# A change to a kernel

A Trainium2 kernel in Tile. Each change is traced through the code before it is run; then its result is given, and at the end why.

## The inputs

From the reference program:

~~~python
D_MODEL = 1024
BATCH = 1
SEQ = 256
DEPTH = 2
GRID_W = 64
NORM_EPS = 1e-6
NA_HEADS = 8
NA_HEAD_DIM = 64
NA_WIDTH = NA_HEADS * NA_HEAD_DIM
NA_KH_MAX = 8
NA_KW = 16
SSD_D_INNER = D_MODEL
SSD_HEAD_DIM = 64
SSD_HEADS = SSD_D_INNER // SSD_HEAD_DIM
SSD_GROUPS = 4
SSD_STATE = 128
SSD_CONV = 4
SSD_CHUNK = 128
SSD_CONV_DIM = SSD_D_INNER + 2 * SSD_GROUPS * SSD_STATE
DT_MIN = 0.001
DT_MAX = 0.1
EVEN_SPLITS = [NA_WIDTH, 2 * NA_WIDTH, 3 * NA_WIDTH,
               3 * NA_WIDTH + SSD_D_INNER,
               3 * NA_WIDTH + SSD_D_INNER + SSD_CONV_DIM]
EVEN_IN_WIDTH = 3 * NA_WIDTH + SSD_D_INNER + SSD_CONV_DIM + 2 * SSD_HEADS
EVEN_MIX_WIDTH = NA_WIDTH + SSD_D_INNER
GQA_HEADS = 16
GQA_KV_HEADS = 4
GQA_HEAD_DIM = 64
GQA_Q_WIDTH = GQA_HEADS * GQA_HEAD_DIM
GQA_KV_WIDTH = GQA_KV_HEADS * GQA_HEAD_DIM
ODD_IN_WIDTH = GQA_Q_WIDTH + 2 * GQA_KV_WIDTH
ROPE_THETA = 10000.0
Q_BLOCK = 128
FFN_HIDDEN = -(-8 * D_MODEL // (3 * 256)) * 256
N_ODD = DEPTH // 2
def setup_inputs(seed=0):
    out = dict(first_inputs(seed))
    for name, value in second_inputs(seed + 1).items():
        if name != "x":
            out[name + "_2"] = value
    return out
def setup_inputs(seed=0):
    import zlib
    import numpy as np
    out = dict(_drawn_inputs(seed))
    spreads = {}
    factors = {'na_q_norm': 8.0,
     'na_k_norm': 8.0,
     'na_rel_bias': 8.0,
     'ssd_conv_b': 4.103,
     'ssd_D': 6.524,
     'ssd_out_norm': 3.158,
     'odd_mix_norm': 8.0,
     'gqa_q_norm': 8.0,
     'gqa_k_norm': 8.0,
     'ffn_norm': 2.9,
     'g_attn_grp_2': 21.872,
     'g_pool_grp_2': 22.448,
     'g_ple_2': 20.202,
     'g_mix_pre_2': 8.0,
     'pool_scale_2': 8.0,
     'g_mix_post_2': 8.0,
     'g_ffn_pre_2': 8.0,
     'g_ffn_post_2': 8.0}
    for name, (base, spread) in spreads.items():
        noise = np.random.default_rng([zlib.crc32(name.encode()), seed]).standard_normal(out[name].shape)
        drawn = base * np.exp(spread * noise) if base else spread * noise
        out[name] = __import__('jax').numpy.asarray(drawn.astype(out[name].dtype))
    for name, factor in factors.items():
        out[name] = (out[name] * factor).astype(out[name].dtype)
    return out
~~~

## The kernel

This version passes the check below. Parts that the changes do not touch are left out, as marked.

~~~python
import math
from contextlib import ExitStack
import concourse.bass as bass
import concourse.tile as tile
from concourse import mybir
from concourse._compat import with_exitstack
F32 = mybir.dt.float32
F32R = mybir.dt.float32r
I32 = mybir.dt.int32
AF = mybir.ActivationFunctionType
ALU = mybir.AluOpType
AX = mybir.AxisListType
PSUM = bass.MemoryType.PSUM
P = 128
D = 1024
T = 256
NT = 2
KD = 8
FF = 2816
FC = 11
FK = 22
EPS = 1e-6
NEG = -1.0e30
PV = {}
# ... lines 25 to 32 left out
NPV = _o
BV = {}
# ... lines 35 to 38 left out
NBV = _o
CV = {}
_o = 0
for _n, _w in (
    ("ident", 128), ("ones", 128), ("up", 128), ("lo", 128), ("sgt", 128), ("slt", 128),
    ("namask", 256), ("causal", 256), ("cos", 128), ("sin", 128),
):
    CV[_n] = (_o, _o + _w)
    _o += _w
NCV = _o
@with_exitstack
def model_kernel(ctx, tc, a, out, stop=None):
    nc = tc.nc
    vec, act, pe, gp = nc.vector, nc.scalar, nc.tensor, nc.gpsimd
    cpool = ctx.enter_context(tc.tile_pool(name="cpool", bufs=1))
    wraw = ctx.enter_context(tc.tile_pool(name="wraw", bufs=3))
    wsp = ctx.enter_context(tc.tile_pool(name="wsp", bufs=6))
    sm = ctx.enter_context(tc.tile_pool(name="sm", bufs=2))
    ps = ctx.enter_context(tc.tile_pool(name="ps", bufs=4, space=PSUM))
    x = [cpool.tile([P, D], F32, tag=f"x{t}", name=f"x{t}") for t in range(NT)]
    pv = cpool.tile([P, NPV], F32, tag="pv", name="pv")
    cst = cpool.tile([P, NCV], F32, tag="cst", name="cst")
    bv = cpool.tile([P, NBV], F32, tag="bv", name="bv")
    def pcol(name, i):
        o = PV[name][0] + i
        return pv[:, o:o + 1]
    def cc(name):
        return cst[:, CV[name][0]:CV[name][1]]
    def brow(name):
        return bv[:, BV[name][0]:BV[name][1]]
    ident = cc("ident")
    mhalf = cpool.tile([P, 16], F32, tag="mhalf", name="mhalf")
    gp.memset(mhalf, -0.5)
    def acc_tile(nm):
        return ps.tile([P, 512], F32, tag="acc", name=nm, bufs=4)
    def sc_tile(nm):
        return ps.tile([P, 512], F32, tag="sc", name=nm, bufs=2)
    def tp_tile(nm):
        return ps.tile([P, 512], F32, tag="tp", name=nm, bufs=2)
    def wload(src, k0, kn, nm, cols=512):
        raw = wraw.tile([P, 4, 512], F32, tag="raw", name=f"raw_{nm}_{k0}")
        nc.sync.dma_start(raw[:, 0:kn, 0:cols], src[:, k0:k0 + kn, :])
        res = []
        for i in range(0, kn, 2):
            n = min(2, kn - i)
            wh = wsp.tile([P, 2, 512], F32R, tag="wh", name=f"wh_{nm}_{k0 + i}")
            wl = wsp.tile([P, 2, 512], F32R, tag="wl", name=f"wl_{nm}_{k0 + i}")
            act.copy(wh[:, 0:n, 0:cols], raw[:, i:i + n, 0:cols])
            vec.tensor_tensor(out=wl[:, 0:n, 0:cols], in0=raw[:, i:i + n, 0:cols],
                              in1=wh[:, 0:n, 0:cols].bitcast(F32), op=ALU.subtract)
            for j in range(n):
                res.append((wh[:, j, 0:cols], wl[:, j, 0:cols]))
        return res
    def mm3(acc, x2, w2, start, stop):
        pe.matmul(acc, lhsT=x2[0], rhs=w2[0], start=start, stop=False)
        pe.matmul(acc, lhsT=x2[0], rhs=w2[1], start=False, stop=False)
        pe.matmul(acc, lhsT=x2[1], rhs=w2[0], start=False, stop=stop)
    def run(gen, n=None):
        while n is None or n > 0:
            try:
                next(gen)
            except StopIteration:
                return
            if n is not None:
                n -= 1
    def gemm(src, K, xf, done, nm, touter=0, kfirst=0, klast=None, accs=None, cols=512, pre=None):
        klast = K if klast is None else klast
        if accs is None:
            accs = [acc_tile(f"acc_{nm}_{t}") for t in range(NT)]
        pend = []
        for k0 in range(kfirst, klast, 4):
            kn = min(4, klast - k0)
            ws = pre if pre is not None and k0 == 0 else wload(src, k0, kn, nm, cols)
            for i in range(kn):
                k = k0 + i
                if klast == K and k >= K - touter:
                    pend.append((k, ws[i]))
                    continue
                for t in range(NT):
                    mm3(accs[t][:, 0:cols], xf(k, t), ws[i], k == 0, k == K - 1)
                if k == K - 1:
                    for t in range(NT):
                        done(t, accs[t])
                yield
        if pend:
            for t in range(NT):
                for k, w in pend:
                    mm3(accs[t][:, 0:cols], xf(k, t), w, k == 0, k == K - 1)
                done(t, accs[t])
                yield
    def gp_rms(ss_ap, n, width, nm):
        ms = sm.tile([P, n], F32, tag="gms", name=f"ms_{nm}", bufs=4)
        r = sm.tile([P, n], F32, tag="gr", name=f"r_{nm}", bufs=8)
        gp.tensor_scalar(out=ms, in0=ss_ap, scalar1=1.0 / width, scalar2=EPS, op0=ALU.mult, op1=ALU.add)
        gp.tensor_tensor(out=r, in0=ms, in1=mhalf[:, 0:n], op=ALU.pow)
        return r
    def sqsum(src, acc_ap, nm):
        j = sm.tile([P, 512], F32, tag="junk", name=f"junk_{nm}", bufs=1)
        act.activation(j[:, 0:src.shape[-1]], src, AF.Square, accum_out=acc_ap)
    def softplus(v, n, nm):
        nv = sm.tile([P, n], F32, tag="sp0", name=f"sp0_{nm}", bufs=1)
        e = sm.tile([P, n], F32, tag="sp1", name=f"sp1_{nm}", bufs=1)
        z = sm.tile([P, n], F32, tag="sp2", name=f"sp2_{nm}", bufs=1)
        q = sm.tile([P, n], F32, tag="sp3", name=f"sp3_{nm}", bufs=1)
        z2 = sm.tile([P, n], F32, tag="sp4", name=f"sp4_{nm}", bufs=1)
        vec.scalar_tensor_tensor(out=nv, in0=v, scalar=-1.0, in1=v, op0=ALU.mult, op1=ALU.min)
        act.activation(e, nv, AF.Exp)
        vec.tensor_scalar(out=z, in0=e, scalar1=2.0, scalar2=None, op0=ALU.add)
        vec.reciprocal(out=z, in_=z)
        vec.tensor_tensor(out=z, in0=z, in1=e, op=ALU.mult)
        vec.tensor_tensor(out=z2, in0=z, in1=z, op=ALU.mult)
        vec.tensor_scalar(out=q, in0=z2, scalar1=1.0 / 17.0, scalar2=None, op0=ALU.mult)
        for d in (15, 13, 11, 9, 7, 5, 3):
            vec.scalar_tensor_tensor(out=q, in0=q, scalar=1.0 / d, in1=z2, op0=ALU.add, op1=ALU.mult)
        vec.scalar_tensor_tensor(out=q, in0=q, scalar=1.0, in1=z, op0=ALU.add, op1=ALU.mult)
        vec.tensor_scalar(out=z2, in0=v, scalar1=0.0, scalar2=None, op0=ALU.max)
        vec.scalar_tensor_tensor(out=q, in0=q, scalar=2.0, in1=z2, op0=ALU.mult, op1=ALU.add)
        return q
    def split_T(src, t, dst, kbase, gname, g0, nm, n=4):
        tp = tp_tile(f"tp_{nm}")
        for j in range(n):
            pe.transpose(tp[:, j * P:(j + 1) * P], src[:, j * P:(j + 1) * P], ident)
        if gname is None:
            h = dst[0][:, t, kbase:kbase + n, :]
            l = dst[1][:, t, kbase:kbase + n, :]
            tv = tp[:, 0:n * P].rearrange("p (k c) -> p k c", k=n)
            act.copy(h, tv)
            vec.tensor_tensor(out=l, in0=tv, in1=h.bitcast(F32), op=ALU.subtract)
            return
        for j in range(n):
            tv = tp[:, j * P:(j + 1) * P]
            h = dst[0][:, t, kbase + j, :]
            l = dst[1][:, t, kbase + j, :]
            g = pcol(gname, g0 + j)
# ... lines 173 to 175 left out
    def xT_alloc(nm):
        return tuple(cpool.tile([P, NT, KD, P], F32R, tag=f"xT{s}", name=f"xT{s}_{nm}") for s in "hl")
    def xT_acc(xT):
        return lambda k, t: (xT[0][:, t, k, :], xT[1][:, t, k, :])
    class Prep:
        def __init__(self, gname, nm):
            self.g, self.nm = gname, nm
            self.xT = xT_alloc(nm)
            self.ss = [sm.tile([P, 2], F32, tag=f"ss{t}", name=f"ss{t}_{nm}") for t in range(NT)]
            self.r = [None, None]
            self.cnt = [0, 0]
        def half(self, n, t):
            xh = x[t][:, n * 512:(n + 1) * 512]
            split_T(xh, t, self.xT, 4 * n, self.g, 4 * n, f"{self.nm}_{n}_{t}")
            sqsum(xh, self.ss[t][:, n:n + 1], f"{self.nm}_{n}_{t}")
            self.cnt[t] += 1
            if self.cnt[t] == 2:
                s = sm.tile([P, 1], F32, tag="sst", name=f"sst_{self.nm}_{t}")
                gp.tensor_tensor(out=s, in0=self.ss[t][:, 0:1], in1=self.ss[t][:, 1:2], op=ALU.add)
                self.r[t] = gp_rms(s, 1, D, f"{self.nm}_{t}")
    def resid(n, t, acc):
        xh = x[t][:, n * 512:(n + 1) * 512]
        vec.tensor_tensor(out=xh, in0=acc, in1=xh, op=ALU.add)
    def ffn_up(pool, src, xT, r, nm, touter0=0):
        hT = []
        for c in range(FC):
            hh = pool.tile([P, NT, 2, P], F32R, tag=f"hh{c}", name=f"hh{c}_{nm}")
            hl = pool.tile([P, NT, 2, P], F32R, tag=f"hl{c}", name=f"hl{c}_{nm}")
            hT.append((hh, hl))
        rh, rc = [], []
        for t in range(NT):
            u = sm.tile([P, 1], F32, tag="rh", name=f"rh_{nm}_{t}", bufs=4)
            v = sm.tile([P, 1], F32, tag="rc", name=f"rc_{nm}_{t}", bufs=4)
            gp.tensor_scalar(out=u, in0=r[t], scalar1=0.5, scalar2=None, op0=ALU.mult)
            gp.tensor_tensor(out=v, in0=u, in1=r[t], op=ALU.mult)
            rh.append(u)
            rc.append(v)
        for c in range(FC):
            hids = [None, None]
            def done(t, acc, c=c, hids=hids):
                th = pool.tile([P, 256], F32, tag="th", name=f"th_{nm}_{c}_{t}", bufs=2)
                tg = pool.tile([P, 256], F32, tag="tg", name=f"tg_{nm}_{c}_{t}", bufs=2)
                hid = pool.tile([P, 256], F32, tag="hid", name=f"hid_{nm}_{c}_{t}", bufs=3)
                act.activation(th, acc[:, 0:256], AF.Tanh, scale=rh[t])
                vec.scalar_tensor_tensor(out=tg, in0=th, scalar=1.0, in1=acc[:, 0:256],
                                         op0=ALU.add, op1=ALU.mult)
                vec.scalar_tensor_tensor(out=hid, in0=acc[:, 256:512], scalar=rc[t], in1=tg,
                                         op0=ALU.mult, op1=ALU.mult)
                hids[t] = hid
                if t == 1:
                    tp = tp_tile(f"tph_{nm}_{c}")
                    tv = tp.rearrange("p (t k c) -> p t k c", t=2, k=2)
                    for tt in range(NT):
                        for j in range(2):
                            pe.transpose(tv[:, tt, j, :], hids[tt][:, j * P:(j + 1) * P], ident)
                    act.copy(hT[c][0], tv)
                    vec.tensor_tensor(out=hT[c][1], in0=tv, in1=hT[c][0].bitcast(F32), op=ALU.subtract)
            run(gemm(src[c], KD, xT_acc(xT), done, f"{nm}u{c}", touter=touter0 if c == 0 else 0))
        return lambda k, t: (hT[k // 2][0][:, t, k % 2, :], hT[k // 2][1][:, t, k % 2, :])
    def attn_unit(pool, nm, qk, nk, bias, vf, oap, after=None):
        KT = nk // P
        n = 2 * KT
        st = {}
        def scores():
            sc = sc_tile(f"sc_{nm}")
            sv = sc[:, 0:2 * nk].rearrange("p (h k) -> p h k", h=2)
            for h in range(2):
                qk(h, sv[:, h, :])
            p = pool.tile([P, 512], F32, tag="sp", name=f"p_{nm}", bufs=3)
            pvw = p[:, 0:2 * nk].rearrange("p (h k) -> p h k", h=2)
            src = sv
            if bias is not None:
                vec.tensor_tensor(out=pvw, in0=sv, in1=bias(), op=ALU.add)
                src = pvw
            mx = sm.tile([P, 2], F32, tag="mx", name=f"mx_{nm}", bufs=4)
            su = sm.tile([P, 2], F32, tag="su", name=f"su_{nm}", bufs=4)
            vec.tensor_reduce(out=mx, in_=src, axis=AX.X, op=ALU.max, negate=True)
            for h in range(2):
                act.activation(pvw[:, h, :], src[:, h, :], AF.Exp, bias=mx[:, h:h + 1],
                               accum_out=su[:, h:h + 1])
            vec.reciprocal(out=su, in_=su)
            st.update(p=p, su=su)
        def transposes():
            tp = tp_tile(f"pt_{nm}")
            for i in range(n):
                pe.transpose(tp[:, i * P:(i + 1) * P], st["p"][:, i * P:(i + 1) * P], ident)
            pT = pool.tile([P, 512], F32, tag="pT", name=f"pT_{nm}", bufs=2)
            act.copy(pT[:, 0:n * P], tp[:, 0:n * P])
            st["pT"] = pT
        def values():
            o = tp_tile(f"o_{nm}")
            ov = o[:, 0:128].rearrange("p (h d) -> p h d", h=2)
            for h in range(2):
                for kt in range(KT):
                    i = h * KT + kt
                    pe.matmul(ov[:, h, :], lhsT=st["pT"][:, i * P:(i + 1) * P], rhs=vf(h, kt),
                              start=kt == 0, stop=kt == KT - 1)
            vec.tensor_tensor(out=oap, in0=ov, in1=st["su"].unsqueeze(2).to_broadcast([P, 2, 64]), op=ALU.mult)
            if after is not None:
                after()
        return scores, transposes, values
    def pipeline(units, dist):
        for slot in range(len(units) + dist[-1]):
            for j, d in enumerate(dist):
                if 0 <= slot - d < len(units):
                    units[slot - d][j]()
            yield
    def weave(main, other, plan):
        for n in plan:
            run(main, 1)
            run(other, n)
        run(main)
        run(other)
    with ExitStack() as ph:
        E = ph.enter_context(tc.tile_pool(name="E", bufs=1))
        h0 = cpool.tile([P, KD, T], F32R, tag="xTh", name="h0")
        l0 = cpool.tile([P, KD, T], F32R, tag="xTl", name="l0")
        nc.sync.dma_start(pv, a["pvec"])
        warm = sm.tile([P, 1], F32, tag="warm", name="warm", bufs=1)
        act.activation(warm, mhalf[:, 0:1], AF.Exp)
        xts = [E.tile([P, 4, T], F32, tag="xs", name=f"xt{i}", bufs=2) for i in range(2)]
        ws_q = []
        for i in range(4):
            nc.sync.dma_start(xts[i // 2][:, 2 * (i % 2):2 * (i % 2) + 2], a["xT"][:, 2 * i:2 * i + 2])
            if i < 2:
                ws_q += wload(a["w_qkz"][0], 2 * i, 2, "e0")
            for k in (2 * i, 2 * i + 1):
                xt = xts[k // 4][:, k % 4, :]
                g = pcol("g_even", k)
                vec.tensor_scalar(out=h0[:, k, :], in0=xt, scalar1=g, scalar2=None, op0=ALU.mult)
                vec.scalar_tensor_tensor(out=l0[:, k, :], in0=xt, scalar=g,
                                         in1=h0[:, k, :].bitcast(F32), op0=ALU.mult, op1=ALU.subtract)
        def x0(k, t):
            return (h0[:, k, t * P:(t + 1) * P], l0[:, k, t * P:(t + 1) * P])
        for t in range(NT):
            nc.sync.dma_start(x[t], a["x"][t])
        nc.sync.dma_start(cst, a["consts"])
        nc.sync.dma_start(bv, a["bvec"].partition_broadcast(P))
        ss = sm.tile([P, 2], F32, tag="ss0", name="ss_in")
        rbc = E.tile([P, T], F32, tag="rbc", name="rbc")
        rps = sc_tile("rps")
        r0, rh0 = [], []
        for t in range(NT):
            j = E.tile([P, D], F32, tag="cb3", name=f"xj{t}", bufs=3)
            act.activation(j, x[t], AF.Square, accum_out=ss[:, t:t + 1])
            r = gp_rms(ss[:, t:t + 1], 1, D, f"in{t}")
            r0.append(r)
            u = sm.tile([P, 1], F32, tag="rh0", name=f"rh0_{t}")
            gp.tensor_scalar(out=u, in0=r, scalar1=0.5, scalar2=None, op0=ALU.mult)
            rh0.append(u)
            dg = E.tile([P, P], F32, tag="cy", name=f"dg{t}", bufs=2)
            vec.tensor_scalar(out=dg, in0=ident, scalar1=r, scalar2=None, op0=ALU.mult)
            pe.matmul(rps[:, t * P:(t + 1) * P], lhsT=cc("ones"), rhs=dg, start=True, stop=True)
        act.copy(rbc, rps[:, 0:T])
        cw = sm.tile([P, 64], F32, tag="cw", name="cw", bufs=1)
        cb = sm.tile([P, 16], F32, tag="cb", name="cb", bufs=1)
        gp.tensor_scalar(out=cw, in0=pv[:, PV["conv_w"][0]:PV["conv_w"][1]], scalar1=0.5, scalar2=None, op0=ALU.mult)
        gp.tensor_scalar(out=cb, in0=pv[:, PV["conv_b"][0]:PV["conv_b"][1]], scalar1=0.5, scalar2=None, op0=ALU.mult)
        xpads = []
        for i in range(3):
            xp = E.tile([P, 260], F32, tag=f"xp{i}", name=f"xp{i}")
            gp.memset(xp[:, 0:2], 0.0)
            gp.memset(xp[:, 258:260], 0.0)
            xpads.append(xp)
        bc = [E.tile([P, 2, T], F32, tag="bc", name=f"bc{i}", bufs=4) for i in range(4)]
        xs = [E.tile([P, D], F32, tag="xs", name=f"xs{t}", bufs=2) for t in range(NT)]
        def xbc_chunk(c):
            accs = [acc_tile(f"xbc{c}_{j}") for j in range(4)]
            for k0 in range(0, KD, 4):
                ws = wload(a["w_xbc"][c], k0, 4, f"xbc{c}")
                for i in range(4):
                    k = k0 + i
                    wh, wl = ws[i]
                    for j in range(4):
                        cs = slice(j * P, (j + 1) * P)
                        d = accs[j][:, 0:T]
                        pe.matmul(d, lhsT=wh[:, cs], rhs=h0[:, k, :], start=k == 0, stop=False)
                        pe.matmul(d, lhsT=wh[:, cs], rhs=l0[:, k, :], start=False, stop=False)
                        pe.matmul(d, lhsT=wl[:, cs], rhs=h0[:, k, :], start=False, stop=k == KD - 1)
                    if k < KD - 1:
                        yield
            sT = []
            for j in range(4):
                ch = c * 4 + j
                xp = xpads[j % 3]
                vec.tensor_tensor(out=xp[:, 2:258], in0=accs[j][:, 0:T], in1=rbc, op=ALU.mult)
                y = E.tile([P, T], F32, tag="cy", name=f"cy{ch}", bufs=2)
                act.activation(y, xp[:, 0:T], AF.Identity, scale=cw[:, ch:ch + 1], bias=cb[:, ch:ch + 1])
                for k in range(1, 4):
                    vec.scalar_tensor_tensor(out=y, in0=xp[:, k:k + T], scalar=cw[:, k * 16 + ch:k * 16 + ch + 1],
                                             in1=y, op0=ALU.mult, op1=ALU.add)
                th = E.tile([P, T], F32, tag="cth", name=f"cth{ch}", bufs=2)
                act.activation(th, y, AF.Tanh)
                if c >= 2:
                    dst = bc[(c - 2) * 2 + j // 2][:, j % 2, :]
                else:
                    dst = E.tile([P, T], F32, tag="xsT", name=f"xsT{ch}", bufs=4)
                    sT.append(dst)
                vec.scalar_tensor_tensor(out=dst, in0=th, scalar=1.0, in1=y, op0=ALU.add, op1=ALU.mult)
            if c < 2:
                for t in range(NT):
                    tp = tp_tile(f"txs{c}_{t}")
                    for j in range(4):
                        pe.transpose(tp[:, j * P:(j + 1) * P], sT[j][:, t * P:(t + 1) * P], ident)
                    act.copy(xs[t][:, c * 512:(c + 1) * 512], tp)
            yield
        qkv = [[E.tile([P, 512], F32, tag="q2", name=f"qkv{c}_{t}", bufs=6) for t in range(NT)] for c in range(3)]
        def done_qk(c):
            def done(t, acc):
                s = qkv[c][t]
                act.activation(s, acc, AF.Copy, scale=r0[t])
                j = E.tile([P, 512], F32, tag="sp", name=f"qj{c}_{t}", bufs=3)
                act.activation(j, s, AF.Square)
                s8 = sm.tile([P, 8], F32, tag="s8", name=f"s8_{c}_{t}")
                vec.tensor_reduce(out=s8, in_=j.rearrange("p (h d) -> p h d", h=8), axis=AX.X, op=ALU.add)
                r8 = gp_rms(s8, 8, 64, f"qk{c}_{t}")
                sv = s.rearrange("p (h d) -> p h d", h=8)
                gp.tensor_tensor(out=sv, in0=sv, in1=r8.unsqueeze(2).to_broadcast([P, 8, 64]), op=ALU.mult)
            return done
        dv = sm.tile([P, NT, 2, 16], F32, tag="dv", name="dv", bufs=1)
        def done_v(i):
            def done(t, acc):
                act.activation(qkv[2][t][:, i * 256:(i + 1) * 256], acc[:, 0:256], AF.Copy, scale=r0[t])
                vec.scalar_tensor_tensor(out=dv[:, t, i, :], in0=acc[:, 256:272], scalar=r0[t],
                                         in1=brow("dt_bias")[:, i * 16:(i + 1) * 16], op0=ALU.mult, op1=ALU.add)
            return done
        qkT = []
        gq8 = sm.tile([P, 1], F32, tag="gq8", name="gq8", bufs=1)
        gp.tensor_scalar(out=gq8, in0=pcol("na_q", 0), scalar1=0.125, scalar2=None, op0=ALU.mult)
        def qk_T(c):
            halves = []
            for i in range(2):
                qt = E.tile([P, 2, T], F32, tag="y2", name=f"qkT{c}_{i}", bufs=4)
                tp = tp_tile(f"tqk{c}_{i}")
                tv = tp.rearrange("p (j t c) -> p j t c", j=2, t=2)
                for t in range(NT):
                    for j in range(2):
                        pe.transpose(tv[:, j, t, :], qkv[c][t][:, (2 * i + j) * P:(2 * i + j + 1) * P], ident)
                act.activation(qt, tp.rearrange("p (j s) -> p j s", j=2), AF.Copy,
                               scale=gq8 if c == 0 else pcol("na_k", 0))
                halves.append(qt)
            qkT.append(halves)
        run(gemm(a["w_qkz"][0], KD, x0, done_qk(0), "e0", pre=ws_q))
        run(xbc_chunk(2))
        run(gemm(a["w_qkz"][1], KD, x0, done_qk(1), "e1"))
        qk_T(0)
        run(xbc_chunk(3))
        run(gemm(a["w_vdt"][0], KD, x0, done_v(0), "ev0", cols=272))
        run(gemm(a["w_vdt"][1], KD, x0, done_v(1), "ev1", cols=272))
        qk_T(1)
        dtv = softplus(dv.rearrange("p t d h -> p (t d h)"), NT * 32, "dt").rearrange("p (t d h) -> p t d h", t=2, d=2)
        eA = sm.tile([P, 32], F32, tag="eA", name="eA", bufs=1)
        act.activation(eA, brow("A_log"), AF.Exp)
        av = sm.tile([P, NT, 2, 16], F32, tag="av", name="av", bufs=1)
# ... lines 430 to 435 left out
        eac = sm.tile([P, 4, 16], F32, tag="eac", name="eac", bufs=1)
        act.activation(eac, cps[:, 0:64].rearrange("p (i h) -> p i h", i=4), AF.Exp)
        ea = {1: eac[:, 0, :], 0: eac[:, 2, :]}
        wde = sm.tile([P, 2, 16], F32, tag="wde", name="wde", bufs=1)
        vec.tensor_tensor(out=wde[:, 0, :], in0=eac[:, 1, :], in1=dtv[:, 0, 0, :], op=ALU.mult)
        vec.tensor_tensor(out=wde[:, 1, :], in0=eac[:, 3, :], in1=dtv[:, 1, 1, :], op=ALU.mult)
        nao = [E.tile([P, 512], F32, tag=f"nao{t}", name=f"nao{t}") for t in range(NT)]
        mA = tuple(E.tile([P, NT, 4, P], F32R, tag=f"mA{s}", name=f"mA{s}") for s in "hl")
        def na_unit(t, pr):
            i, e = pr // 2, pr % 2
            def bias():
                b = E.tile([P, 2, T], F32, tag="am", name=f"nab{t}_{pr}", bufs=4)
                nc.sync.dma_start(b, a["na_bias"][t, pr])
                gp.tensor_tensor(out=b, in0=b, in1=cc("namask").unsqueeze(1).to_broadcast([P, 2, T]), op=ALU.add)
                return b
            def qk(h, acc):
                s = slice(e * 64, (e + 1) * 64)
                pe.matmul(acc, lhsT=qkT[0][i][s, h, t * P:(t + 1) * P], rhs=qkT[1][i][s, h, :], start=True, stop=True)
# ... lines 454 to 462 left out
        cbd = E.tile([P, NT, 4, P], F32, tag="cb3", name="cbd", bufs=3)
        cbo = E.tile([P, NT, 4, P], F32, tag="cb3", name="cbo", bufs=3)
        for s in range(NT):
            for gp2 in range(2):
# ... lines 467 to 471 left out
                gs = slice(2 * gp2, 2 * gp2 + 2)
                act.copy(cbd[:, s, gs, :], sv[:, :, s * P:(s + 1) * P])
                act.copy(cbo[:, s, gs, :], sv[:, :, (1 - s) * P:(2 - s) * P])
        ysb, ops, mB = {}, {}, []
        def ssd_unit(t, g):
# ... lines 477 to 482 left out
            def decays():
                sc = tp_tile(f"seg{t}_{g}")
                for d in range(2):
                    am = E.tile([P, 4, P], F32, tag="am", name=f"am{t}_{g}_{d}", bufs=4)
# ... lines 487 to 490 left out
                dw = E.tile([P, 4, P], F32, tag="q2", name=f"dw{t}_{g}", bufs=6)
# ... lines 492 to 497 left out
                m = E.tile([P, 4, P], F32, tag="sp", name=f"m{t}_{g}", bufs=3)
# ... lines 499 to 501 left out
                if gi == 0:
                    we = E.tile([P, 8, 64], F32, tag="q2", name=f"xe_{t}_{hf}", bufs=6)
                    gp.tensor_tensor(out=we, in0=xs[so][:, cs].rearrange("p (h d) -> p h d", h=8),
                                     in1=wde[:, so, hs].unsqueeze(2).to_broadcast([P, 8, 64]), op=ALU.mult)
                    xD = E.tile([P, 8, 64], F32, tag="bc", name=f"xD_{t}_{hf}", bufs=4)
# ... lines 507 to 510 left out
            def products():
# ... lines 512 to 522 left out
                if gi == 1:
                    y = E.tile([P, 8, 64], F32, tag="y2", name=f"y_{t}_{hf}", bufs=4)
# ... lines 525 to 532 left out
        def done_z(c):
            def done(t, acc):
                zh = E.tile([P, 512], F32, tag="bc", name=f"zh{c}_{t}", bufs=4)
                tz = E.tile([P, 512], F32, tag="pT", name=f"tz{c}_{t}", bufs=2)
                act.activation(zh, acc, AF.Copy, scale=rh0[t])
                act.activation(tz, acc, AF.Tanh, scale=rh0[t])
                vec.scalar_tensor_tensor(out=zh, in0=tz, scalar=1.0, in1=zh, op0=ALU.add, op1=ALU.mult)
                zg[t, c] = zh
                gate(t, c)
            return done
        def gate(t, c):
# ... lines 544 to 547 left out
            s2 = sm.tile([P, 2], F32, tag="s2", name=f"s2_{c}_{t}")
# ... lines 549 to 554 left out
            if len(mB) == c:
                mB.append((E.tile([P, NT, 4, P], F32R, tag="mBh0", name=f"mBh{c}") if c == 0 else
                           E.tile([P, NT, 4, P], F32R, tag="xs", name=f"mBh{c}", bufs=2),
                           E.tile([P, NT, 4, P], F32R, tag="cb3", name=f"mBl{c}", bufs=3)))
# ... lines 559 to 561 left out
        def zgen():
            for c in range(2):
                yield from gemm(a["w_qkz"][2 + c], KD, x0, done_z(c), f"z{c}")
        weave(ssd, zgen(), [2] * 8)
        mixs = [mA, mB[0], mB[1]]
        def mixf(k, t):
            m = mixs[k // 4]
            return (m[0][:, t, k % 4, :], m[1][:, t, k % 4, :])
# ... lines 570 to 573 left out
                def done(t, acc, n=n):
                    resid(n, t, acc)
                    prep.half(n, t)
                run(gemm(a["w_out_e"][n], 12, mixf, done, f"eo{n}", kfirst=k0, klast=k1, accs=accs[n]))
    def dump():
        for t in range(NT):
            nc.sync.dma_start(out[t], x[t])
    if stop == 1:
        return dump()
    def w2_plain(src, hf, gname, nm):
        prep = Prep(gname, nm)
        for n in range(2):
            def done(t, acc, n=n):
                resid(n, t, acc)
                prep.half(n, t)
            run(gemm(src[n], FK, hf, done, f"{nm}d{n}"))
        return prep
    with tc.tile_pool(name="F0", bufs=1) as F:
# ... lines 592 to 595 left out
    with tc.tile_pool(name="O", bufs=1) as O:
        tabs = {}
        for nm in ("gq", "gk"):
            g = brow(nm)
            if nm == "gq":
                gs = O.tile([P, 64], F32, tag="gs", name="gs")
                gp.tensor_scalar(out=gs, in0=g, scalar1=0.125, scalar2=None, op0=ALU.mult)
                g = gs
            C = O.tile([P, NT, 64], F32, tag=f"C{nm}", name=f"C{nm}")
            S = O.tile([P, NT, 64], F32, tag=f"S{nm}", name=f"S{nm}")
            gp.tensor_tensor(out=C, in0=cc("cos").rearrange("p (t d) -> p t d", t=2),
                             in1=g.unsqueeze(1).to_broadcast([P, NT, 64]), op=ALU.mult)
            sv = cc("sin").rearrange("p (t d) -> p t d", t=2)
            for t in range(NT):
                for e in range(2):
                    gp.tensor_tensor(out=S[:, t, e::2], in0=sv[:, t, e::2], in1=g[:, 1 - e::2], op=ALU.mult)
            tabs[nm] = (C, S)
        def rope(src, nh, t, tab, nm):
            C, S = tabs[tab]
            j = O.tile([P, 512], F32, tag="rj", name=f"rj_{nm}", bufs=1)
            jv = j[:, 0:nh * 64].rearrange("p (h d) -> p h d", h=nh)
            act.activation(jv, src, AF.Square)
            s8 = sm.tile([P, nh], F32, tag="s8", name=f"s8_{nm}")
            vec.tensor_reduce(out=s8, in_=jv, axis=AX.X, op=ALU.add)
            r8 = gp_rms(s8, nh, 64, nm)
            q = O.tile([P, 512], F32, tag="rq", name=f"rq_{nm}", bufs=2)
            qv = q[:, 0:nh * 64].rearrange("p (h d) -> p h d", h=nh)
            tm = O.tile([P, 512], F32, tag="rt", name=f"rt_{nm}", bufs=2)
            tv = tm[:, 0:nh * 64].rearrange("p (h d) -> p h d", h=nh)
            gp.tensor_tensor(out=qv, in0=src, in1=C[:, t, :].unsqueeze(1).to_broadcast([P, nh, 64]), op=ALU.mult)
            for e in range(2):
                vec.tensor_tensor(out=tv[:, :, e::2], in0=src[:, :, 1 - e::2],
                                  in1=S[:, t, e::2].unsqueeze(1).to_broadcast([P, nh, 32]), op=ALU.mult)
            vec.tensor_tensor(out=qv, in0=qv, in1=tv, op=ALU.add)
            return q, qv, r8.unsqueeze(2).to_broadcast([P, nh, 64])
        kT = O.tile([P, 4, T], F32, tag="kT", name="kT")
        vv = [None, None]
        rr = prep.r
        xf = xT_acc(prep.xT)
        def done_kv(t, acc):
            ks = O.tile([P, 512], F32, tag="q2", name=f"kv{t}", bufs=4)
            act.activation(ks, acc, AF.Copy, scale=rr[t])
            vv[t] = ks
            kd = O.tile([P, 4, 2, 64], F32, tag="kd", name=f"kd{t}", bufs=2)
            q, qv, r8 = rope(ks[:, 0:256].rearrange("p (h d) -> p h d", h=4), 4, t, "gk", f"k{t}")
            for e in range(2):
                vec.tensor_tensor(out=kd[:, :, e, :], in0=qv, in1=r8, op=ALU.mult)
            tp = tp_tile(f"tk{t}")
            for g in range(4):
                pe.transpose(tp[:, g * P:(g + 1) * P], kd[:, g, :, :].rearrange("p e d -> p (e d)"), ident)
            act.copy(kT[:, :, t * P:(t + 1) * P], tp.rearrange("p (g s) -> p g s", g=4))
        qT = [O.tile([P, NT, 4, P], F32, tag=f"qT{c}", name=f"qT{c}") for c in range(2)]
        def done_q(c):
            def done(t, acc):
                qs = O.tile([P, 512], F32, tag="q2", name=f"q{c}_{t}", bufs=4)
                act.activation(qs, acc, AF.Copy, scale=rr[t])
                q, qv, r8 = rope(qs.rearrange("p (h d) -> p h d", h=8), 8, t, "gq", f"q{c}_{t}")
                vec.tensor_tensor(out=qv, in0=qv, in1=r8, op=ALU.mult)
                tp = tp_tile(f"tq{c}_{t}")
                for j in range(4):
                    pe.transpose(tp[:, j * P:(j + 1) * P], q[:, j * P:(j + 1) * P], ident)
                act.copy(qT[c][:, t, :, :], tp.rearrange("p (j s) -> p j s", j=4))
            return done
        ot = [O.tile([P, D], F32, tag=f"ot{t}", name=f"ot{t}") for t in range(NT)]
        mo = tuple(O.tile([P, NT, KD, P], F32R, tag=f"mo{s}", name=f"mo{s}") for s in "hl")
        def ga_unit(c, t, pr):
            i, e = pr // 2, pr % 2
            def qk(h, acc):
                s = slice(e * 64, (e + 1) * 64)
                pe.matmul(acc, lhsT=qT[c][s, t, 2 * (i % 2) + h, :], rhs=kT[s, i, :], start=True, stop=True)
            return attn_unit(O, f"ga{t}_{pr}", qk, T, None,
                             lambda h, kt: vv[kt][:, 256 + i * 64:256 + (i + 1) * 64],
                             ot[t].rearrange("p (j e d) -> p j e d", e=2, d=64)[:, 2 * i:2 * i + 2, e, :],
                             after=(lambda: split_T(ot[t][:, c * 512:(c + 1) * 512], t, mo, 4 * c, None, 0,
                                                    f"ot{c}_{t}")) if pr % 4 == 3 else None)
        prep = Prep("g_ffn1", "f1")
        accs = [[acc_tile(f"oo{n}_{t}") for t in range(NT)] for n in range(2)]
        def ogen(k0):
            for n in range(2):
                def done(t, acc, n=n):
                    resid(n, t, acc)
                    prep.half(n, t)
                yield from gemm(a["w_out_o"][n], KD, xT_acc(mo), done, f"oo{n}", kfirst=k0, klast=k0 + 4, accs=accs[n])
        run(gemm(a["w_qkv_o"][1], KD, xf, done_q(0), "oq0"))
        run(gemm(a["w_qkv_o"][0], KD, xf, done_kv, "okv"))
        og = gemm(a["w_qkv_o"][2], KD, xf, done_q(1), "oq1")
        run(og, 3)
        ga = pipeline([ga_unit(c, t, pr) for c in range(2) for t in range(NT) for pr in range(4 * c, 4 * c + 4)],
                      (0, 2, 3))
        for _ in range(5):
            run(ga, 1)
            run(og, 1)
        run(ga, 7)
        weave(ga, ogen(0), [1] * 8)
        run(ogen(4))
    if stop == 3:
        return dump()
    with tc.tile_pool(name="F1", bufs=1) as F:
        hf = ffn_up(F, a["w13_1"], prep.xT, prep.r, "fb")
        prep = w2_plain(a["w2_1"], hf, "g_mixpre", "mp")
    if stop == 4:
        return dump()
    LP = ctx.enter_context(tc.tile_pool(name="LP", bufs=1))
    eg = [LP.tile([P, D], F32, tag=f"eg{t}", name=f"eg{t}") for t in range(NT)]
    class Post:
        def __init__(self, gb, nxt, nm):
            self.gb, self.nxt, self.nm = gb, nxt, nm
            self.ss = [sm.tile([P, 2], F32, tag=f"ps{t}", name=f"ps{t}_{nm}") for t in range(NT)]
            self.tm = {}
        def half(self, n, t, acc):
            sqsum(acc, self.ss[t][:, n:n + 1], f"{self.nm}_{n}_{t}")
            tm = LP.tile([P, 512], F32, tag="ptm", name=f"ptm_{self.nm}_{n}_{t}", bufs=4)
            vec.tensor_tensor(out=tm, in0=acc, in1=self.gb[:, n * 512:(n + 1) * 512], op=ALU.mult)
            self.tm[n, t] = tm
            if (0, t) in self.tm and (1, t) in self.tm:
                s = sm.tile([P, 1], F32, tag="sst", name=f"sst_{self.nm}_{t}")
                gp.tensor_tensor(out=s, in0=self.ss[t][:, 0:1], in1=self.ss[t][:, 1:2], op=ALU.add)
                r = gp_rms(s, 1, D, f"{self.nm}_{t}")
                for m in range(2):
                    xh = x[t][:, m * 512:(m + 1) * 512]
                    vec.scalar_tensor_tensor(out=xh, in0=self.tm[m, t], scalar=r, in1=xh, op0=ALU.mult, op1=ALU.add)
                    self.nxt(m, t)
    gpl = LP.tile([P, D], F32, tag="gpl", name="gpl")
    nc.sync.dma_start(gpl, a["g_ple"].partition_broadcast(P))
    ess = [sm.tile([P, 2], F32, tag=f"es{t}", name=f"ess{t}", bufs=1) for t in range(NT)]
    def ppgen():
        pw = wload(a["pT"], 0, 2, "pT", 256)
        for n in range(2):
            def done(t, acc, n=n):
                sqsum(acc, ess[t][:, n:n + 1], f"e{n}_{t}")
                vec.tensor_tensor(out=eg[t][:, n * 512:(n + 1) * 512], in0=acc,
                                  in1=gpl[:, n * 512:(n + 1) * 512], op=ALU.mult)
            yield from gemm(a["w_pleproj"][n], 2, lambda k, t: tuple(w[:, t * P:(t + 1) * P] for w in pw[k]),
                            done, f"pp{n}")
        for t in range(NT):
            s = sm.tile([P, 1], F32, tag="sst", name=f"sse{t}")
            gp.tensor_tensor(out=s, in0=ess[t][:, 0:1], in1=ess[t][:, 1:2], op=ALU.add)
            r = gp_rms(s, 1, D, f"e{t}")
            vec.tensor_scalar(out=eg[t], in0=eg[t], scalar1=r, scalar2=0.5, op0=ALU.mult, op1=ALU.mult)
    gmp = LP.tile([P, D], F32, tag="gpost", name="gmp", bufs=1)
    nc.sync.dma_start(gmp, a["g_mix_post"].partition_broadcast(P))
    with tc.tile_pool(name="S", bufs=1) as S:
        psc = S.tile([P, 512], F32, tag="psc", name="psc")
        nc.sync.dma_start(psc, a["pool_scale"].partition_broadcast(P))
        band = S.tile([P, 4, 384], F32, tag="band", name="band")
        nc.sync.dma_start(band, a["band"])
        wpl = S.tile([P, 4, P], F32, tag="wpl", name="wpl")
# ... lines 743 to 746 left out
        for t in range(NT):
            v = sm.tile([P, 1], F32, tag="rc", name=f"r8_{t}", bufs=4)
            gp.tensor_scalar(out=v, in0=rr[t], scalar1=0.125, scalar2=None, op0=ALU.mult)
            r8.append(v)
        qa = [S.tile([P, 8, 66], F32, tag=f"qa{t}", name=f"qa{t}") for t in range(NT)]
        ka = [S.tile([P, 8, 66], F32, tag=f"ka{t}", name=f"ka{t}") for t in range(NT)]
        qaT = S.tile([P, 8, T], F32, tag="qaT", name="qaT")
        kaT = S.tile([P, 8, T], F32, tag="kaT", name="kaT")
        vs = [S.tile([P, 512], F32, tag=f"vs{t}", name=f"vs{t}") for t in range(NT)]
        fv = sm.tile([P, NT, 8], F32, tag="fv", name="fv", bufs=1)
        def done_qf(i):
            def done(t, acc):
                act.activation(qa[t][:, 4 * i:4 * i + 4, 0:64], acc[:, 0:256].rearrange("p (h d) -> p h d", h=4),
                               AF.Copy, scale=rr[t])
                vec.scalar_tensor_tensor(out=fv[:, t, 4 * i:4 * i + 4], in0=acc[:, 256:260], scalar=rr[t],
                                         in1=brow("b_f")[:, 4 * i:4 * i + 4], op0=ALU.mult, op1=ALU.add)
            return done
        def aug_T(c, t):
            aug, dT = (qa, qaT) if c == 0 else (ka, kaT)
            for i in range(2):
                tp = tp_tile(f"ta{c}_{t}_{i}")
                for j in range(4):
                    pe.transpose(tp[0:66, j * P:(j + 1) * P], aug[t][:, 4 * i + j, :], ident)
                act.copy(dT[0:66, 4 * i:4 * i + 4, t * P:(t + 1) * P],
                         tp[0:66, :].rearrange("p (j s) -> p j s", j=4))
        run(gemm(a["w_qf"][0], KD, xf, done_qf(0), "sq0", cols=260))
        run(gemm(a["w_qf"][1], KD, xf, done_qf(1), "sq1", cols=260))
        fn = sm.tile([P, NT * 8], F32, tag="fn", name="fn", bufs=1)
        vec.tensor_scalar(out=fn, in0=fv.rearrange("p t h -> p (t h)"), scalar1=-1.0, scalar2=None, op0=ALU.mult)
        sp = softplus(fn, NT * 8, "lf")
        cps = sc_tile("ccum")
        pe.matmul(cps[:, 0:8], lhsT=cc("up"), rhs=sp[:, 0:8], start=True, stop=True)
# ... lines 779 to 786 left out
        def done_k(t, acc):
            act.activation(ka[t][:, :, 0:64], acc.rearrange("p (h d) -> p h d", h=8), AF.Copy, scale=r8[t])
            aug_T(1, t)
# ... lines 790 to 792 left out
        us = [S.tile([P, 512], F32, tag=f"us{t}", name=f"us{t}") for t in range(NT)]
        run(gemm(a["w_kvu"][2], KD, xf, lambda t, acc: act.activation(us[t], acc, AF.Copy, scale=rr[t]), "su"))
        at = [S.tile([P, 512], F32, tag=f"qa{t}", name=f"at{t}") for t in range(NT)]
        m2 = [tuple(S.tile([P, NT, 4, P], F32R, tag=f"m2{s}{i}", name=f"m2{s}{i}") for s in "hl") for i in range(2)]
        def grp_norm(buf, t, i, gname, nm):
            s1 = sm.tile([P, 1], F32, tag="sst", name=f"s1_{nm}")
            sqsum(buf, s1, nm)
            r = gp_rms(s1, 1, 512, nm)
            vec.tensor_scalar(out=buf, in0=buf, scalar1=r, scalar2=None, op0=ALU.mult)
            split_T(buf, t, m2[i], 0, gname, 0, nm)
        yT = S.tile([P, 4, T], F32, tag="yT", name="yT")
        for i in range(2):
            yps = sc_tile(f"yps{i}")
            yv = yps.rearrange("p (g s) -> p g s", g=2)
            for gi in range(2):
# ... lines 808 to 811 left out
                pe.matmul(yv[:, gi, P:T], lhsT=us[1][:, cs], rhs=band[:, g, T:384], start=False, stop=True)
            act.copy(yT[:, 2 * i:2 * i + 2, :], yv)
        for t in range(NT):
            mps = sc_tile(f"mps{t}")
# ... lines 816 to 820 left out
        def fa_unit(t, pr):
            nk = (t + 1) * P
            def qk(h, acc):
                hd = 2 * pr + h
                pe.matmul(acc, lhsT=qaT[0:66, hd, t * P:(t + 1) * P], rhs=kaT[0:66, hd, 0:nk], start=True, stop=True)
            return attn_unit(S, f"fa{t}_{pr}", qk, nk,
                             lambda: cc("causal")[:, T - nk:T].unsqueeze(1).to_broadcast([P, 2, nk]),
                             lambda h, kt: vs[kt][:, (2 * pr + h) * 64:(2 * pr + h + 1) * 64],
                             at[t][:, pr * P:(pr + 1) * P].rearrange("p (h d) -> p h d", h=2),
                             after=(lambda: grp_norm(at[t], t, 0, "g_agrp", f"at{t}")) if pr == 3 else None)
# ... lines 831 to 833 left out
        def pool_first(k, t):
            m = m2[1 - k // 4]
            return (m[0][:, t, k % 4, :], m[1][:, t, k % 4, :])
        def sogen():
            for n in range(2):
                yield from gemm(a["w_out2"][n], KD, pool_first, None, f"so{n}", kfirst=0, klast=4, accs=accs[n])
# ... lines 840 to 842 left out
        for _ in range(3):
# ... lines 844 to 853 left out
    gfp = LP.tile([P, D], F32, tag="gpost", name="gfp", bufs=1)
    nc.sync.dma_start(gfp, a["g_ffn_post"].partition_broadcast(P))
    with tc.tile_pool(name="F2", bufs=1) as F:
        hf = ffn_up(F, a["w_gu2"], prep.xT, prep.r, "fc", touter0=8)
        xTl = xT_alloc("pg")
        def nxt(m, t):
            split_T(x[t][:, m * 512:(m + 1) * 512], t, xTl, 4 * m, None, 0, f"pg{m}_{t}")
            xh = x[t][:, m * 512:(m + 1) * 512]
            vec.tensor_tensor(out=xh, in0=xh, in1=eg[t][:, m * 512:(m + 1) * 512], op=ALU.add)
# ... lines 863 to 865 left out
    with tc.tile_pool(name="G", bufs=1) as G:
        for n in range(2):
            def done(t, acc, n=n):
                s = slice(n * 512, (n + 1) * 512)
                th = G.tile([P, 512], F32, tag="gth", name=f"gth{n}_{t}", bufs=2)
                act.activation(th, acc, AF.Tanh, scale=0.5)
                vec.tensor_tensor(out=th, in0=th, in1=eg[t][:, s], op=ALU.mult)
                vec.tensor_tensor(out=th, in0=th, in1=x[t][:, s], op=ALU.add)
                nc.sync.dma_start(out[t][:, s], th)
            run(gemm(a["w_plegate"][n], KD, xT_acc(xTl), done, f"pg{n}", touter=8 if n == 0 else 4))
def _layout(inputs):
# ... lines 877 to 881 left out
    def chunks(w, n=512):
        K, N = w.shape
        return ca(w.reshape(K // P, P, N // n, n).transpose(2, 1, 0, 3))
    def pairs(g, u):
        K, N = g.shape
        gu = np.stack([g.reshape(K // P, P, N // 256, 256), u.reshape(K // P, P, N // 256, 256)], axis=3)
        return ca(gu.transpose(2, 1, 0, 3, 4).reshape(N // 256, P, K // P, 512))
    def pvec(v):
        return v.reshape(-1, P).T
# ... lines 891 to 907 left out
    namask = np.tile(np.where(inwin, 0.0, NEG), (2, 4))
# ... lines 909 to 913 left out
    sin = np.repeat(np.sin(ang), 2, axis=1) * np.tile([-1.0, 1.0], 32)
# ... lines 915 to 959 left out
def kernel(**inputs):
# ... lines 961 to 967 left out
    for name, arr in _layout(inputs).items():
        arrays[f"in_{name}_dram"] = arr
        args[name] = nc.dram_tensor(f"in_{name}_dram", arr.shape, _mybir.dt.from_np(arr.dtype),
                                    kind="ExternalInput").ap()
    res = nc.dram_tensor("out_0_dram", (NT, P, D), F32, kind="ExternalOutput").ap()
# ... lines 973 to 977 left out
~~~

## The check

Each version is built for the chip and then run in the instruction-level simulator with its race detector on. The run must end, and the outputs must be finite and agree with the reference within bounds. A version can fail by a data race, a semaphore race, a deadlock, NaN or inf, wrong values, a read of memory that it has not written, or a refusal by the build. The simulator fills memory that was never written with NaN and refuses most reads of bytes that still belong to an earlier tile. Tile gives a tile its slot at its first write; tiles of one tag take their slots in the order in which the code first writes them, while other ready work may be reordered; a deadlock over slots is found when the kernel is built. The race detector takes semaphore waits and drains, with what follows from them, as order. Queue order serves between TensorE's matmuls and transposes, except in the row-tile case below; on another engine it does not order a compute instruction's write after an earlier compute instruction's read, whatever the distance. It also counts as data races, when nothing orders them, two engines on one PSUM bank and 32-partition quadrant, reads included; two matmuls from different row tiles of one tiling mode into one bank and quadrant; and two Pool instructions in which different Q7 cores both read or both write the same 16 partitions, the cores being counted from each operand's start partition. A wait on an engine's compute instruction covers its earlier compute instructions. Most reads of SBUF or PSUM bytes last written under another tensor's name are refused, padding included.

## Change 1, to the kernel above

~~~diff
--- before.py
+++ after.py
@@ -93,6 +93,18 @@
         pe.matmul(acc, lhsT=x2[0], rhs=w2[0], start=start, stop=False)
         pe.matmul(acc, lhsT=x2[0], rhs=w2[1], start=False, stop=False)
         pe.matmul(acc, lhsT=x2[1], rhs=w2[0], start=False, stop=stop)
+    later = []
+    def defer(n, fn):
+        later.append([n, fn])
+    def tick():
+        for e in later:
+            e[0] -= 1
+        for e in [e for e in later if e[0] <= 0]:
+            later.remove(e)
+            e[1]()
+    def flush():
+        while later:
+            tick()
     def run(gen, n=None):
         while n is None or n > 0:
             try:
@@ -119,12 +131,14 @@
                 if k == K - 1:
                     for t in range(NT):
                         done(t, accs[t])
+                tick()
                 yield
         if pend:
             for t in range(NT):
                 for k, w in pend:
                     mm3(accs[t][:, 0:cols], xf(k, t), w, k == 0, k == K - 1)
                 done(t, accs[t])
+                tick()
                 yield
     def gp_rms(ss_ap, n, width, nm):
         ms = sm.tile([P, n], F32, tag="gms", name=f"ms_{nm}", bufs=4)
@@ -279,6 +293,7 @@
             for j, d in enumerate(dist):
                 if 0 <= slot - d < len(units):
                     units[slot - d][j]()
+            tick()
             yield
     def weave(main, other, plan):
         for n in plan:
@@ -353,6 +368,7 @@
                         pe.matmul(d, lhsT=wh[:, cs], rhs=l0[:, k, :], start=False, stop=False)
                         pe.matmul(d, lhsT=wl[:, cs], rhs=h0[:, k, :], start=False, stop=k == KD - 1)
                     if k < KD - 1:
+                        tick()
                         yield
             sT = []
             for j in range(4):
@@ -378,6 +394,7 @@
                     for j in range(4):
                         pe.transpose(tp[:, j * P:(j + 1) * P], sT[j][:, t * P:(t + 1) * P], ident)
                     act.copy(xs[t][:, c * 512:(c + 1) * 512], tp)
+            tick()
             yield
         qkv = [[E.tile([P, 512], F32, tag="q2", name=f"qkv{c}_{t}", bufs=6) for t in range(NT)] for c in range(3)]
         def done_qk(c):
@@ -640,10 +657,12 @@
             q, qv, r8 = rope(ks[:, 0:256].rearrange("p (h d) -> p h d", h=4), 4, t, "gk", f"k{t}")
             for e in range(2):
                 vec.tensor_tensor(out=kd[:, :, e, :], in0=qv, in1=r8, op=ALU.mult)
-            tp = tp_tile(f"tk{t}")
-            for g in range(4):
-                pe.transpose(tp[:, g * P:(g + 1) * P], kd[:, g, :, :].rearrange("p e d -> p (e d)"), ident)
-            act.copy(kT[:, :, t * P:(t + 1) * P], tp.rearrange("p (g s) -> p g s", g=4))
+            def fin():
+                tp = tp_tile(f"tk{t}")
+                for g in range(4):
+                    pe.transpose(tp[:, g * P:(g + 1) * P], kd[:, g, :, :].rearrange("p e d -> p (e d)"), ident)
+                act.copy(kT[:, :, t * P:(t + 1) * P], tp.rearrange("p (g s) -> p g s", g=4))
+            defer(4, fin)
         qT = [O.tile([P, NT, 4, P], F32, tag=f"qT{c}", name=f"qT{c}") for c in range(2)]
         def done_q(c):
             def done(t, acc):
@@ -651,10 +670,12 @@
                 act.activation(qs, acc, AF.Copy, scale=rr[t])
                 q, qv, r8 = rope(qs.rearrange("p (h d) -> p h d", h=8), 8, t, "gq", f"q{c}_{t}")
                 vec.tensor_tensor(out=qv, in0=qv, in1=r8, op=ALU.mult)
-                tp = tp_tile(f"tq{c}_{t}")
-                for j in range(4):
-                    pe.transpose(tp[:, j * P:(j + 1) * P], q[:, j * P:(j + 1) * P], ident)
-                act.copy(qT[c][:, t, :, :], tp.rearrange("p (j s) -> p j s", j=4))
+                def fin():
+                    tp = tp_tile(f"tq{c}_{t}")
+                    for j in range(4):
+                        pe.transpose(tp[:, j * P:(j + 1) * P], q[:, j * P:(j + 1) * P], ident)
+                    act.copy(qT[c][:, t, :, :], tp.rearrange("p (j s) -> p j s", j=4))
+                defer(4 + t, fin)
             return done
         ot = [O.tile([P, D], F32, tag=f"ot{t}", name=f"ot{t}") for t in range(NT)]
         mo = tuple(O.tile([P, NT, KD, P], F32R, tag=f"mo{s}", name=f"mo{s}") for s in "hl")
@@ -679,13 +700,13 @@
         run(gemm(a["w_qkv_o"][1], KD, xf, done_q(0), "oq0"))
         run(gemm(a["w_qkv_o"][0], KD, xf, done_kv, "okv"))
         og = gemm(a["w_qkv_o"][2], KD, xf, done_q(1), "oq1")
-        run(og, 3)
+        run(og, 4)
         ga = pipeline([ga_unit(c, t, pr) for c in range(2) for t in range(NT) for pr in range(4 * c, 4 * c + 4)],
                       (0, 2, 3))
-        for _ in range(5):
+        for _ in range(4):
             run(ga, 1)
             run(og, 1)
-        run(ga, 7)
+        run(ga, 8)
         weave(ga, ogen(0), [1] * 8)
         run(ogen(4))
     if stop == 3:
~~~

### Trace

1. The hunks, in order.
   - Hunk 1 adds the host-side list `later` with `defer`, `tick` and `flush`. No buffer is touched.
   - Hunk 2 adds `tick()` in `gemm` before both `yield`s.
   - Hunk 3 adds `tick()` per slot in `pipeline`.
   - Hunks 4 and 5 add `tick()` in `xbc_chunk`.
   - Hunk 6 (`done_kv`) moves `tp_tile`, four transposes of `kd` and the copy into `kT` into `fin`, deferred by 4. Tags: tp (2 banks), kd (2 slots).
   - Hunk 7 (`done_q`) moves the transposes of `q` (tag rq, 2 slots) and the copy into `qT[c]` into `fin`, deferred by `4 + t`.
   - Hunk 8 changes `run(og, 3)` to 4, the interleave loop from 5 to 4, and `run(ga, 7)` to 8.

2. List mechanics. `tick` decrements every entry, then fires those with `e[0] <= 0`, iterating over a fresh list. Could `later.remove(e)` drop the wrong entry when two counts are equal? Equality compares `[n, fn]`, and two `fin` functions are distinct objects, so each removal hits its own entry. No `fin` calls `defer`. Only `done_kv` and `done_q` call `defer` in the printed code, so the ticks in the E phase, the FFNs and the S phase find an empty list, provided it has been drained (step 7).

3. Closures. Does a late `fin` see the wrong `t`, `kd` or `q`? `t` is a parameter of `done`, and `kd` and `q` are its locals, so each call makes its own cells. `c` belongs to the `done_q(c)` call. The generator variable `c` in the `ga` list is a different scope. `kT`, `qT` and `ident` are not rebound within the O block. This closes.

4. First countdown, `oq0`. Here K=8 and touter=0, so nothing goes to `pend`. At k=7 `done(0)` defers 4 and `done(1)` defers 5; the tick after them gives 3, 4. Exhausting the generator adds no tick. In `okv`, k=0 gives 2, 3; k=1 gives 1, 2; k=2 fires t=0; k=3 fires t=1. Both halves of `qT[0]` are written in program order by `okv` k=3.

5. Second countdown, `okv`. At k=7 both calls use `defer(4, fin)`, and the tick gives 3, 3. `run(og, 4)` performs k=0 to 3 of `oq1`: 2,2; 1,1; 0,0 at k=2, where both fire in list order. Does slot 0 of `ga` read `kT` before it is written? `qk` reads `kT[s, i, :]`, all 256 columns. Columns 0:128 and 128:256 are both written at og k=2, and `ga` is first advanced after og k=3. With the old `run(og, 3)` k=2 would also have been reached, so the margin is one step.

6. Third countdown, `oq1`. The four-trip loop runs ga slots 0 to 3 alternating with og k=4 to 7. On the last trip slot 3 comes first, then k=7 defers 4 and 5 and ticks to 3, 4. `run(ga, 8)` covers slots 4 to 11: slot 4 gives 2, 3; slot 5 gives 1, 2; slot 6 fires t=0; slot 7 fires t=1. Which unit first reads `qT[1]`? The list is c=0,t=0 (units 0-3), c=0,t=1 (4-7), c=1,t=0 (8-11), c=1,t=1 (12-15). With distance 0 for scores, unit 8 scores at slot 8 and unit 12 at slot 12. In `qk` for pr=4, `qT[c][s, t, 2 * (i % 2) + h, :]` reads t=0, whose copy was issued at slot 6. Both copies precede slot 8, although slot 7's tick is the last possible one for t=1's neighbour. So no read precedes its write.

7. Drain. After slot 7 the list is empty, so it does not matter that `flush` is never called. Total og steps: 3+5=8 before, 4+4=8 now. Slots before the weave: 5+7=12 before, 4+8=12 now. The weave therefore starts at slot 12 as it did.

8. `mo` read by `ogen(0)`. It reads k=0 to 3 for both t. The last writer is unit 7's `after`, in `values` at slot 7+3=10. `ogen(0)` first advances after slot 12. Half c=1, t=1 comes from unit 15 at slot 18, the final slot (16+3=19 slots), before `run(ogen(4))`.

9. Slots of rq (2). Could holding `q` longer form a cycle? First-write order is q0_0, q0_1, k0, k1, q1_0, q1_1. Slots for k0 and k1 need the transposes of q0_0 and q0_1, written at okv k=2 and 3, while k0 is first written at okv k=7. k0 and k1 are read last by the immediate multiplies into `kd`, so q1_0 and q1_1 need nothing deferred. The deferred reads of q1_0 and q1_1 at slots 6 and 7 have no successor in tag rq. No cycle arises.

10. The kd tag has exactly two tiles in two slots, kd0 and kd1, so no reuse. Tag q2 (4 slots): order q0_0, q0_1, kv0, kv1, q1_0, q1_1; kv0 and kv1 live on through `vv`, while the last reads of q0_0 and q0_1 are in `rope`, undeferred. Tags rt, rj, s8 and gr have no deferred access.

11. Tag tp (2 banks). Is some tp tile left open when a `fin` asks for one? In `fin` the transposes and the draining `act.copy` are adjacent. In a slot, `transposes()` ends with its copy and `values()` ends with the multiply that reads `o` or, where `after` is given, with `split_T`, which reads its own tp tile before it returns; `tick()` comes after both. No tp tile stays half used across a tick, so each new tile waits only on earlier finished work. Total PSUM is still 4+2+2=8 banks.

12. Transposes now land between the `mm3` groups of an open accumulation. Does a transpose's clearing of has_written bits hurt? The Trainium skill's PSUM page limits the clear to the 2 KiB bank of the output. The acc tiles own whole banks distinct from tp, so partial sums at `okv` k=2 and `oq1` k=2 keep their bits. Four transposes share a tp bank on disjoint columns and none accumulates.

13. Row tiles. `qk` operands on partitions 0:64 or 64:128 write sc banks; the moved transposes use all 128 partitions and tp banks. Different row tiles do not meet in one bank through this change. Where a bank passes on, the ACT or Vector read of the earlier tile stands between, and Tile tracks it.

14. Acc tag: the `oo` tiles are first written in `ogen(0)`, after `done` has read `oq1`'s accumulators at k=7. The new `Prep`'s xTh/xTl are first written in `ogen(4)`'s `done`, after the last read of the old xT at og k=7. `qT` and `kT` copies by ACT are tracked against later PE reads. Operands, dtypes and engines of the moved instructions are identical.

15. Omitted lines (ssd_unit, gate and the rest) contain only no-op ticks as far as the printed code shows, and decide nothing here. Weighing: no fault was found. The riskiest access is unit 8's read of `qT[1]` at slot 8, closed by the firing at slots 6 and 7 under `run(ga, 8)`; next is unit 0's read of `kT`, closed by `run(og, 4)`. The forecast is a pass.

Verdict before the run: it passes the check (chance of passing: 95 in 100).

### Result

The version passed the check.

## Why change 1 passed

A near version read memory that it had not written, or went out of bounds:

~~~text
RuntimeError: Attempt to read data for sbuf tensor qT1_3735 (id: 663) accessed memory that's potentially conflicting with
  - hl2_fa_2249 (line 217, id: 389)
~~~

From that version to this one:

~~~diff
--- before.py
+++ after.py
@@ -676,5 +676,5 @@
                         pe.transpose(tp[:, j * P:(j + 1) * P], q[:, j * P:(j + 1) * P], ident)
                     act.copy(qT[c][:, t, :, :], tp.rearrange("p (j s) -> p j s", j=4))
-                defer(5 + t, fin)
+                defer(4 + t, fin)
             return done
         ot = [O.tile([P, D], F32, tag=f"ot{t}", name=f"ot{t}") for t in range(NT)]
@@ -701,11 +701,11 @@
         run(gemm(a["w_qkv_o"][0], KD, xf, done_kv, "okv"))
         og = gemm(a["w_qkv_o"][2], KD, xf, done_q(1), "oq1")
-        run(og, 3)
+        run(og, 4)
         ga = pipeline([ga_unit(c, t, pr) for c in range(2) for t in range(NT) for pr in range(4 * c, 4 * c + 4)],
                       (0, 2, 3))
-        for _ in range(5):
+        for _ in range(4):
             run(ga, 1)
             run(og, 1)
-        run(ga, 7)
+        run(ga, 8)
         weave(ga, ogen(0), [1] * 8)
         run(ogen(4))
~~~

The weakest place is the first read of `qT[1]`. The scores stage of unit 8 reads it at pipeline slot 8, and `units[slot - d][j]()` runs before that slot's `tick()`. The `fin` for t=0 must therefore fire by slot 7's tick.

In the passing version, `run(og, 4)` and the four-trip loop put `oq1`'s k=7 right after slot 3. `defer(4 + t, fin)` gives 4 and 5, and the tick at k=7 leaves 3 and 4. Slots 4 to 7 then fire t=0 at slot 6 and t=1 at slot 7. Unit 12, the first to read t=1, comes at slot 12.

In the near version, `run(og, 3)` and five trips put k=7 after slot 4, and `defer(5 + t, fin)` leaves 4 and 5. Slots 5, 6 and 7 bring t=0 to 1, so it fires only in slot 8's tick, after unit 8's matmul was written into the program. Tile had no write to order that read behind. The message says so: `qT1_3735` is read over bytes of `hl2_fa_2249`, an earlier tile.

The counts come from the code and the refusal from the message. Either differing part alone moves t=0 to slot 7, which is still in time (not run).

On a chip. No chip run of this version is shown, and a pass in the simulator leaves that open.

The trace in hindsight. The forecast was right. Step 6 decided it: k=7 after slot 3, counts 3 and 4, firing at slots 6 and 7, first read at slot 8. The near run confirms that a firing in slot 8's tick is too late. The result settles the open doubts of steps 9 to 11, that the late reads of rq and kd and the late tp requests close no slot cycle in the build. It also settles, for the checker only, that the transposes placed between open accumulations are sound. Step 15's remark on left-out lines carries no weight, since the list is empty outside the deferred spans. The trace named no fault, and the run showed none.

To carry over. When a tile's write is put behind a host-side countdown, count the ticks from the defer to the first consumer's slot, noting whether the tick comes before or after the stage calls in that slot; a read written into the program before its write gets no dependency from Tile.
